# A change to a kernel

A Trainium2 kernel in Tile. Each change is traced through the code before it is run; then its result is given, and at the end why.

## The inputs

From the reference program:

~~~python
D_MODEL = 1024
BATCH = 1
SEQ = 1024
DEPTH = 1
DEC_BATCH = 1
DEC_SEQ = 256
PAST_LEN = 128
F32 = jnp.float32
N_MIXERS = 4
EXPAND = 2
E_WIDTH = EXPAND * D_MODEL
NORM_EPS = 1e-6
CHUNK = 64
HG_DK = 128
HG_HEADS = E_WIDTH // HG_DK
HG_DV = E_WIDTH // HG_HEADS
HY_EMB = 33
HY_BANDS = (HY_EMB - 1) // 2
HY_FH = 64
HY_INNER = 2
HY_SHORT = 3
HY_FAST_DECAY = 0.3
HY_SLOW_DECAY = 1.5
HY_TARGET = 1e-2
HY_FILTER_SCALE = 0.05
RT_HEADS = 4
RT_QK = D_MODEL
RT_DK = RT_QK // RT_HEADS
RT_DV = E_WIDTH // RT_HEADS
RT_ROPE_BASE = 10000.0
LRU_CONV = 4
LRU_BLOCKS = 16
LRU_BS = E_WIDTH // LRU_BLOCKS
LRU_C = 8.0
N_HG = len(range(0, DEPTH, N_MIXERS))
N_HY = len(range(1, DEPTH, N_MIXERS))
N_RT = len(range(2, DEPTH, N_MIXERS))
N_LRU = len(range(3, DEPTH, N_MIXERS))
kernel_name = 'hybrid_bidir_interleaved_encoder'
~~~

The reference program's inputs, by name, type and shape:

~~~text
x_prompt: float32 [1, 1024, 1024]
x_sample: float32 [1, 256, 1024]
c_prompt: float32 [1, 1024]
c_sample: float32 [1, 1024]
ada_w: float32 [1, 1024, 3072]
ada_b: float32 [1, 3072]
norm_g: float32 [1, 1024]
final_g: float32 [1024]
hg_lb: float32 [2, 2048]
hg_w_in: float32 [1, 1024, 10240]
hg_norm_g: float32 [1, 128]
hg_w_out: float32 [1, 2048, 1024]
hy_w_in: float32 [0, 1024, 8192]
hy_b_in: float32 [0, 8192]
hy_conv_w: float32 [0, 3, 6144]
hy_conv_b: float32 [0, 6144]
hy_f_w1: float32 [0, 33, 64]
hy_f_b1: float32 [0, 64]
hy_f_w2: float32 [0, 2, 64, 64]
hy_f_b2: float32 [0, 2, 64]
hy_f_wout: float32 [0, 64, 4096]
hy_f_freq: float32 [0, 64]
hy_skip: float32 [0, 2048]
hy_w_out: float32 [0, 2048, 1024]
rt_w_in: float32 [0, 1024, 6144]
rt_gn_g: float32 [0, 2048]
rt_w_out: float32 [0, 2048, 1024]
lru_w_in: float32 [0, 1024, 4096]
lru_conv_w: float32 [0, 4, 2048]
lru_conv_b: float32 [0, 2048]
lru_gate_w: float32 [0, 2, 2, 16, 128, 128]
lru_gate_b: float32 [0, 2, 2, 2048]
lru_lambda: float32 [0, 2, 2048]
lru_w_out: float32 [0, 2048, 1024]
~~~

## The kernel

This version passes the check below.

~~~python
import itertools
from contextlib import ExitStack
import concourse.bass as bass
import concourse.tile as tile
from concourse import bass_utils, mybir
from concourse.masks import make_identity
from concourse._compat import with_exitstack
F32 = mybir.dt.float32
F32R = mybir.dt.float32r
BF16 = mybir.dt.bfloat16
U32 = mybir.dt.uint32
AF = mybir.ActivationFunctionType
ALU = mybir.AluOpType
PE = mybir.EngineType.PE
PSUM = bass.MemoryType.PSUM
DRAM = bass.MemoryType.DRAM
P = 128
D = 1024
KT = D // P
E = 2048
NH = 16
TP = 1024
TS = 256
T = TP + TS
NT = T // P
C = 64
EPS = 1e-6
SEGS = ((0, 512), (512, 512), (1024, 256))
HP = 400
LAG = (2.0, 7.0)
PACE = (1.3, 0.98)
LAG_LAST = 3.0
PACE_LAST = 0.8
PACE_TAIL = 0.9
LEAD = 5
FIRST = (0, 8)
LAST = (7, 9)
@with_exitstack
def kernel_body(
    ctx: ExitStack,
    tc: tile.TileContext,
    x_prompt: bass.AP,
    x_sample: bass.AP,
    c_prompt: bass.AP,
    c_sample: bass.AP,
    ada_w: bass.AP,
    ada_b: bass.AP,
    norm_g: bass.AP,
    final_g: bass.AP,
    hg_lb: bass.AP,
    hg_w_in: bass.AP,
    hg_norm_g: bass.AP,
    hg_w_out: bass.AP,
    y_prompt: bass.AP,
    y_sample: bass.AP,
):
    nc = tc.nc
    pe, act, dve, pool, sp = nc.tensor, nc.scalar, nc.vector, nc.gpsimd, nc.sync
    w_in = hg_w_in[0].rearrange("(k p) n -> p k n", p=P)
    xs = [x_prompt[0, j * P:(j + 1) * P, :] for j in range(TP // P)] + \
         [x_sample[0, j * P:(j + 1) * P, :] for j in range(TS // P)]
    ys = [y_prompt[0, j * P:(j + 1) * P, :] for j in range(TP // P)] + \
         [y_sample[0, j * P:(j + 1) * P, :] for j in range(TS // P)]
    const = ctx.enter_context(tc.tile_pool(name="const", bufs=1))
    dram = ctx.enter_context(tc.tile_pool(name="dram", bufs=1, space=DRAM))
    ps = ctx.enter_context(tc.tile_pool(name="ps", bufs=1, space=PSUM))
    u_dram = dram.tile([P, NH - 1, T], F32, name="u_dram")
    u_last = dram.tile([P, 1, T], F32, name="u_last")
    gate_dram = dram.tile([2, D], F32, name="gate_dram")
    def pj_bank(name):
        return ps.tile([P, 512], F32, tag="pj", bufs=3, name=name)
    def tu_bank(name):
        return ps.tile([P, 512], F32, tag="tu", bufs=2, name=name)
    ident = const.tile([P, P], F32, name="ident")
    make_identity(nc, ident)
    eps_t = const.tile([P, 1], F32, name="eps_t")
    pool.memset(eps_t, EPS)
    ones_r = const.tile([P, P], F32R, name="ones_r")
    dve.memset(ones_r.bitcast(F32), 1.0 / P)
    lbT = const.tile([P, 2 * NH + 1], F32, name="lbT")
    f_scale = const.tile([P, NH], F32, name="f_scale")
    f_bias = const.tile([P, NH], F32, name="f_bias")
    k_bias = const.tile([P, NH], F32, name="k_bias")
    k_scale = const.tile([P, NH], F32, name="k_scale")
    ng_half = const.tile([P, 1], F32, name="ng_half")
    mod = const.tile([P, 2 * KT, 2], F32, name="mod")
    csT = const.tile([P, KT, 32], F32, name="csT")
    wp = tc.alloc_tile_pool(name="wp", bufs=1, side="right")
    hpool = tc.alloc_tile_pool(name="hpool", bufs=1, side="right")
    h_hi = [hpool.tile([P, KT, sl], F32R, name=f"h_hi{i}") for i, (_, sl) in enumerate(SEGS)]
    h_lo = [hpool.tile([P, KT, sl], F32R, name=f"h_lo{i}") for i, (_, sl) in enumerate(SEGS)]
    def load_w(src, name):
        raw = wp.tile([P, 1024], F32, tag="raw", bufs=2, name=f"{name}_r")
        a, b = src.shape[1], src.shape[2]
        sp.dma_start(raw.rearrange("p (a b) -> p a b", a=a), src)
        hi = wp.tile([P, 1024], F32R, tag="whi", bufs=3, name=f"{name}_h")
        lo = wp.tile([P, 1024], F32R, tag="wlo", bufs=3, name=f"{name}_l")
        act.copy(hi, raw)
        pool.tensor_tensor(lo, raw, hi.bitcast(F32), ALU.subtract)
        return (hi.rearrange("p (a b) -> p a b", a=a), lo.rearrange("p (a b) -> p a b", a=a))
    order = []
    for e in range(NH):
        order += [("q", e), ("ff", e)]
        if e % 2 == 0:
            order.append(("v", e))
        order += [("fb", e), ("z", e)]
    col = {"q": 0, "ff": E, "fb": 2 * E, "z": 4 * E}
    ready = {}
    def fetch(i):
        if i >= len(order):
            return
        kind, e = order[i]
        if kind == "v":
            ready[i] = [load_w(w_in[:, 4 * j:4 * j + 4, 3 * E + e * P:3 * E + (e + 2) * P],
                               f"wv{e}_{j}") for j in range(2)]
        else:
            c = col[kind] + e * P
            ready[i] = load_w(w_in[:, :, c:c + P], f"w{kind}{e}")
    p0 = tc.alloc_tile_pool(name="p0", bufs=1)
    crow = p0.tile([2, D], F32, name="crow")
    sp.dma_start(crow[0:1], c_prompt)
    sp.dma_start(crow[1:2], c_sample)
    aws = []
    for k in range(KT):
        aw = p0.tile([P, 2 * D], F32, tag="aw", bufs=4, name=f"aw{k}")
        sp.dma_start(aw, ada_w[0, k * P:(k + 1) * P, :2 * D])
        aws.append(aw)
        if k == 0:
            lbrow = p0.tile([2 * NH + 1, P], F32, name="lbrow")
            sp.dma_start(lbrow[:2 * NH], hg_lb.rearrange("l (h p) -> (l h) p", p=P))
            sp.dma_start(lbrow[2 * NH:], hg_norm_g)
            abn = p0.tile([24, P], F32, name="abn")
            sp.dma_start(abn[:16], ada_b[0, :2 * D].rearrange("(a p) -> a p", p=P))
            sp.dma_start(abn[16:], norm_g.rearrange("o (a p) -> (o a) p", p=P))
    pool.memset(csT, 0.0)
    cs_ps = tu_bank("cs_ps")
    for k in range(KT):
        pe.transpose(cs_ps[:, 2 * k:2 * k + 2], crow[:, k * P:(k + 1) * P], ident[:2, :2])
    act.activation(csT[:, :, 0:2], cs_ps[:, :2 * KT].rearrange("p (k c) -> p k c", c=2), AF.Silu)
    lb_ps = tu_bank("lb_ps")
    pe.transpose(lb_ps[:, :2 * NH + 1], lbrow, ident[:2 * NH + 1, :2 * NH + 1])
    pe.transpose(lb_ps[:, 64:88], abn, ident[:24, :24])
    dve.tensor_copy(lbT, lb_ps[:, :2 * NH + 1])
    abT = p0.tile([P, 24, 1], F32, name="abT")
    dve.tensor_copy(abT, lb_ps[:, 64:88].unsqueeze(2))
    mod_acc = pj_bank("mod_acc")
    for k in range(KT):
        for j in range(4):
            pe.matmul(mod_acc[32 * j:32 * j + 32, :], csT[:, k, :], aws[k][:, j * 512:(j + 1) * 512],
                      start=k == 0, stop=k == KT - 1)
    mrow = p0.tile([P, 512], F32, name="mrow")
    dve.tensor_copy(mrow, mod_acc)
    mod_ps = tu_bank("mod_ps")
    for c in range(4):
        pe.transpose(mod_ps[:, c * P:(c + 1) * P], mrow[:, c * P:(c + 1) * P], ident)
    mod4 = mod.rearrange("p (j c) r -> p c j r", c=4)
    dve.tensor_copy(mod4, mod_ps.rearrange("p (c j r) -> p c j r", c=4, r=32)[:, :, :, 0:2])
    dve.tensor_tensor(mod, mod, abT[:, :16].broadcast_to([P, 16, 2]), ALU.add)
    dve.tensor_scalar_add(mod[:, KT:], mod[:, KT:], 1.0)
    dve.tensor_tensor(mod[:, KT:], mod[:, KT:], abT[:, 16:].broadcast_to([P, KT, 2]), ALU.mult)
    xp_bank = itertools.cycle((("sc", 2), ("sc", 2), ("tu", 2), ("tu", 2), ("ob", 1)))
    def load_x(si):
        s0, sl = SEGS[si]
        grp = 0 if s0 < TP else 1
        xt = []
        for j in range(s0 // P, (s0 + sl) // P):
            xj = p0.tile([P, D], F32, tag="xj", bufs=7, name=f"xj{j}")
            sp.dma_start(xj, xs[j])
            sq = p0.tile([P, D], F32, tag="sq", bufs=1, name=f"sq{j}")
            ssum = p0.tile([P, 1], F32, tag="ssum", bufs=4, name=f"ssum{j}")
            act.activation(sq, xj, AF.Square, accum_out=ssum)
            rst = p0.tile([P, 1], F32, tag="rst", bufs=4, name=f"rst{j}")
            act.activation(rst, ssum, AF.Sqrt, bias=eps_t, scale=1.0 / D)
            dve.reciprocal(rst, rst)
            dve.tensor_scalar_mul(xj, xj, rst)
            xt.append(xj)
        for k in range(KT):
            tag, bufs = next(xp_bank)
            xp = ps.tile([P, 512], F32, tag=tag, bufs=bufs, name=f"xp{si}_{k}")
            for i, xj in enumerate(xt):
                pe.transpose(xp[:, i * P:(i + 1) * P], xj[:, k * P:(k + 1) * P], ident)
            hv = p0.tile([P, 512], F32, tag="hv", bufs=3, name=f"hv{si}_{k}")
            act.activation(hv[:, :sl], xp[:, :sl], AF.Identity,
                           bias=mod[:, k, grp:grp + 1], scale=mod[:, KT + k, grp:grp + 1])
            hi = h_hi[si][:, k, :]
            dve.tensor_copy(hi, hv[:, :sl])
            (dve if k % 2 else pool).tensor_tensor(h_lo[si][:, k, :], hv[:, :sl],
                                                   hi.bitcast(F32), ALU.subtract)
    for si in range(3):
        load_x(si)
        if si < 2:
            fetch(si)
    def gate_rows():
        aws, acc = {}, []
        def load(k):
            aws[k] = wp.tile([P, 1024], F32, tag="raw", bufs=2, name=f"awg{k}")
            sp.dma_start(aws[k], ada_w[0, k * P:(k + 1) * P, 2 * D:])
        def step(k):
            if k == 0:
                acc.append(pj_bank("gacc"))
            for j in range(4):
                pe.matmul(acc[0][32 * j:32 * j + 32, :256], csT[:, k, :], aws[k][:, j * 256:(j + 1) * 256],
                          start=k == 0, stop=k == KT - 1)
            if k < KT - 1:
                load(k + 1)
                return
            grow = pp.tile([P, 512], F32, tag="kt", bufs=2, name="grow")
            gb_ = grow[:, 256:]
            dve.memset(gb_, 0.0)
            for j in range(4):
                for c in range(2):
                    sp.dma_start(gb_[32 * j + c:32 * j + c + 1],
                                 ada_b[:, 2 * D + j * 256:2 * D + (j + 1) * 256])
            dve.tensor_tensor(grow[:, :256], gb_, acc[0][:, :256], ALU.add)
            for j in range(4):
                sp.dma_start(gate_dram[:, j * 256:(j + 1) * 256], grow[32 * j:32 * j + 2, :256])
        load(0)
        return [lambda k=k: step(k) for k in range(KT)]
    e0 = p0.tile([P, NH], F32, name="e0")
    e1 = p0.tile([P, NH], F32, name="e1")
    mx = p0.tile([P, NH], F32, name="mx")
    dve.tensor_tensor(mx, lbT[:, :NH], lbT[:, NH:2 * NH], ALU.max)
    dve.tensor_tensor(e0, lbT[:, :NH], mx, ALU.subtract)
    dve.tensor_tensor(e1, lbT[:, NH:2 * NH], mx, ALU.subtract)
    act.activation(e0, e0, AF.Exp)
    act.activation(e1, e1, AF.Exp)
    dve.tensor_tensor(e1, e1, e0, ALU.add)
    dve.reciprocal(e1, e1)
    dve.tensor_tensor(e0, e0, e1, ALU.mult)
    dve.tensor_scalar(f_scale, e0, -0.5, 0.5, ALU.mult, ALU.add)
    dve.tensor_tensor(f_bias, e0, f_scale, ALU.add)
    dve.tensor_scalar_mul(k_bias, f_scale, 0.5)
    dve.tensor_scalar_mul(k_scale, f_scale, -0.5)
    dve.tensor_scalar_mul(ng_half, lbT[:, 2 * NH:2 * NH + 1], 0.5)
    p0.release()
    pp = tc.alloc_tile_pool(name="pp", bufs=1)
    reset = pp.tile([P, 512], BF16, name="reset")
    pool.memset(reset, 1.0)
    pool.memset(reset.rearrange("p (n c) -> p n c", c=C)[:, :, 0:1], 0.0)
    m_fw = pp.tile([P, P], F32, name="m_fw")
    m_bw = pp.tile([P, P], F32, name="m_bw")
    pool.memset(m_fw, 1.0)
    pool.memset(m_bw, 1.0)
    pool.affine_select(m_fw, m_fw, pattern=[[1, P]], compare_op=ALU.is_ge, fill=0.0,
                       base=0, channel_multiplier=-1)
    pool.affine_select(m_bw, m_bw, pattern=[[-1, P]], compare_op=ALU.is_ge, fill=0.0,
                       base=0, channel_multiplier=1)
    a_bw = pp.tile([P, 4, P], F32, name="a_bw")
    pool.memset(a_bw, 0.0)
    def t4(tag, bufs, name, si, dt=F32):
        w = SEGS[si][1]
        return pp.tile([P, w], dt, tag=f"{tag}_{w}", bufs=bufs[0] if w == 512 else bufs[1], name=name)
    def chunks(t):
        return t.rearrange("p (n c) -> p n c", c=C)
    def halves(t):
        return t.rearrange("p (n a c) -> p n a c", a=2, c=C)
    v_t, g_t, k_t, q_t, z_t = {}, {}, {}, {}, {}
    f_t, dec_t, a_t, s_t = {}, {}, {}, {}
    def evac_gate(d):
        def f(e, si, acc):
            g = t4("g", (6, 3), f"g{e}_{d}_{si}", si)
            ins = act.activation(g, acc, AF.Tanh, scale=0.5)
            k = t4("k", (3, 2), f"k{e}_{d}_{si}", si)
            pool.tensor_scalar(k, g, k_scale[:, e:e + 1], k_bias[:, e:e + 1], ALU.mult, ALU.add)
            g_t[e, d, si], k_t[e, d, si] = g, k
            return ins
        return f
    def evac_silu(tag, dst):
        def f(e, si, acc):
            t = t4(tag, (3, 1) if tag == "q" else (2, 1), f"{tag}{e}_{si}", si)
            ins = act.activation(t, acc, AF.Tanh, scale=0.5)
            dve.scalar_tensor_tensor(t, t, 1.0, acc, ALU.add, ALU.mult)
            dst[e, si] = t
            return ins
        return f
    evac = {"q": evac_silu("q", q_t), "z": evac_silu("z", z_t), "ff": evac_gate(0), "fb": evac_gate(1)}
    seg_order = {"q": (0, 1, 2), "z": (1, 0, 2), "ff": (0, 1, 2), "fb": (1, 0, 2)}
    def project(kind, e, w, segs):
        hi, lo = w
        for si in segs:
            s0, sl = SEGS[si]
            acc = pj_bank(f"p{kind}{e}_{si}")
            n = 0
            for k in range(KT):
                for a, h in ((hi, h_hi), (hi, h_lo), (lo, h_hi)):
                    pe.matmul(acc[:, :sl], a[:, k, :], h[si][:, k, :],
                              start=n == 0, stop=n == 3 * KT - 1)
                    n += 1
                if k == KT - 1:
                    with tc.high_priority(offset=HP):
                        last = evac[kind](e, si, acc[:, :sl])
                yield 0.65 * sl / 512
        if kind in ("ff", "fb") and (len(segs) == 3 or segs == (2,)):
            with tc.issue_after(last.ins):
                gates(e, 0 if kind == "ff" else 1)
    def project_v(e, w):
        for t in range(NT):
            acc = pj_bank(f"pv{e}_{t}")
            si = min(t // 4, 2)
            c = slice(t * P - SEGS[si][0], (t + 1) * P - SEGS[si][0])
            n = 0
            for k in range(KT):
                hi, lo = w[k // 4]
                for h, a in ((h_hi, hi), (h_hi, lo), (h_lo, hi)):
                    pe.matmul(acc[:, :2 * P], h[si][:, k, c], a[:, k % 4, :],
                              start=n == 0, stop=n == 3 * KT - 1)
                    n += 1
                if k == KT - 1:
                    with tc.high_priority(offset=HP):
                        v = pp.tile([P, 2 * P], F32, tag="v", bufs=11, name=f"vt{e}_{t}")
                        dve.tensor_copy(v, acc[:, :2 * P])
                        v_t[e, t] = v[:, :P]
                        v_t[e + 1, t] = v[:, P:]
                yield 0.33
    def gates(e, d):
        for si in seg_order["ff" if d == 0 else "fb"]:
            g = g_t[e, d, si]
            act.activation(g, g, AF.Ln, bias=f_bias[:, e:e + 1], scale=f_scale[:, e:e + 1])
        mid, last = (32, 63) if d == 0 else (31, 0)
        ca, cb = (0, 1) if d == 0 else (1, 0)
        for si in seg_order["ff" if d == 0 else "fb"]:
            s0, sl = SEGS[si]
            nb, nch = sl // P, sl // C
            g, k, q = g_t[e, d, si], k_t.pop((e, d, si)), q_t[e, si]
            gs = g if d == 0 else g[:, ::-1]
            dve.tensor_tensor_scan(gs, reset[:, :sl], gs, 0.0, ALU.mult, ALU.add)
            qe = t4("qe", (2, 2), f"qe{e}_{d}_{si}", si)
            ke = t4("ke", (2, 2), f"ke{e}_{d}_{si}", si)
            ku = t4("ku", (2, 2), f"ku{e}_{d}_{si}", si)
            xx = t4("xx", (2, 2), f"xx{e}_{d}_{si}", si)
            g3 = chunks(g)
            dve.tensor_tensor(chunks(qe), g3, g3[:, :, mid:mid + 1].broadcast_to([P, nch, C]), ALU.subtract)
            dve.tensor_tensor(chunks(ku), g3[:, :, last:last + 1].broadcast_to([P, nch, C]), g3, ALU.subtract)
            act.activation(ke, qe, AF.Exp, scale=-1.0)
            act.activation(qe, qe, AF.Exp)
            act.activation(ku, ku, AF.Exp)
            act.activation(g, g, AF.Exp)
            g4, q4, k4, u4, x4 = (halves(t) for t in (g, q, k, ku, xx))
            dec = pp.tile([P, nb, 2, 1], F32, tag="dec", bufs=4, name=f"dec{e}_{d}_{si}")
            dve.tensor_copy(dec, g4[:, :, :, last:last + 1])
            ds_ = pp.tile([P, nb], F32, tag="decs", bufs=8, name=f"decs{e}_{d}_{si}")
            dve.tensor_tensor(ds_, dec[:, :, 0, 0], dec[:, :, 1, 0], ALU.mult)
            dec_t[e, d, si] = ds_
            dve.tensor_tensor(ke, ke, k, ALU.mult)
            dve.tensor_tensor(qe, qe, q, ALU.mult)
            dve.tensor_tensor(x4[:, :, ca], u4[:, :, ca], k4[:, :, ca], ALU.mult)
            dve.tensor_tensor(u4[:, :, cb], u4[:, :, cb], k4[:, :, cb], ALU.mult)
            pool.tensor_tensor(u4[:, :, ca], x4[:, :, ca], dec[:, :, cb].broadcast_to([P, nb, C]), ALU.mult)
            dve.tensor_tensor(x4[:, :, cb], g4[:, :, cb], q4[:, :, cb], ALU.mult)
            dve.tensor_tensor(g4[:, :, ca], g4[:, :, ca], q4[:, :, ca], ALU.mult)
            pool.tensor_tensor(g4[:, :, cb], x4[:, :, cb], dec[:, :, ca].broadcast_to([P, nb, C]), ALU.mult)
            f_t[e, d, si] = (qe, ke, ku, x4)
    def attention(e):
        kts = {}
        def used(d, si):
            b0 = SEGS[si][0] // P
            return [(b, b - b0) for b in range(b0, b0 + SEGS[si][1] // P) if b not in (LAST, FIRST)[d]]
        def keys(d, si):
            ku = f_t[e, d, si][2]
            bl = used(d, si)
            tp = tu_bank(f"kt{e}_{d}_{si}")
            for b, i in bl:
                c = slice(i * P, (i + 1) * P)
                pe.transpose(tp[:, c], ku[:, c], ident)
            kt = pp.tile([P, 512], F32, tag="kt", bufs=2, name=f"kts{e}_{d}_{si}")
            c = slice(bl[0][1] * P, (bl[-1][1] + 1) * P)
            dve.tensor_copy(kt[:, c], tp[:, c])
            kts[d, si] = kt
        def states(d, si):
            kt = kts[d, si]
            bl = used(d, si)
            up = tu_bank(f"up{e}_{d}_{si}")
            for b, i in bl if d == 0 else bl[::-1]:
                c = slice(i * P, (i + 1) * P)
                pe.matmul(up[:, c], kt[:, c], v_t[e, b], start=True, stop=True)
            for b, i in bl if d == 0 else bl[::-1]:
                c = slice(i * P, (i + 1) * P)
                s = pp.tile([P, P], F32, tag=f"s{d}", bufs=8, name=f"s{e}_{d}_{b}")
                if b in (FIRST, LAST)[d]:
                    dve.tensor_copy(s, up[:, c])
                else:
                    dve.scalar_tensor_tensor(s, s_t[d, b], dec_t[e, d, si][:, i:i + 1], up[:, c],
                                             ALU.mult, ALU.add)
                s_t[d, b + (1, -1)[d]] = s
        def scores(d, si):
            qe, ke, _, x4 = f_t[e, d, si]
            nb = SEGS[si][1] // P
            ca, cb = (0, 1) if d == 0 else (1, 0)
            sps = ps.tile([P, 4, P], F32, tag="sc", bufs=2, name=f"sc{e}_{d}_{si}")
            for i in range(nb):
                for c in range(2):
                    o = i * P + c * C
                    pe.matmul(sps[c * C:(c + 1) * C, i, c * C:(c + 1) * C],
                              ke[:, o:o + C], qe[:, o:o + C], start=True, stop=True)
                pe.matmul(sps[ca * C:(ca + 1) * C, i, cb * C:(cb + 1) * C],
                          x4[:, i, ca], x4[:, i, cb], start=True, stop=True)
            mshape = [P, nb, P]
            if d == 0:
                dve.memset(sps[32:64, :nb, 0:32], 0.0)
                dve.memset(sps[64:128, :nb, 0:64], 0.0)
                dve.memset(sps[96:128, :nb, 64:96], 0.0)
                a_t[si] = t4("aa", (2, 1), f"aa{e}_{si}", si)
                pool.memset(a_t[si], 0.0)
                dve.copy_predicated(a_t[si].rearrange("p (n c) -> p n c", c=P),
                                    m_fw.bitcast(U32).unsqueeze(1).broadcast_to(mshape), sps[:, :nb])
            else:
                dve.memset(sps[0:32, :nb, 32:64], 0.0)
                dve.memset(sps[0:64, :nb, 64:128], 0.0)
                dve.memset(sps[64:96, :nb, 96:128], 0.0)
                dve.copy_predicated(a_bw[:, :nb], m_bw.bitcast(U32).unsqueeze(1).broadcast_to(mshape),
                                    sps[:, :nb])
                pool.tensor_tensor(a_t[si].rearrange("p (n c) -> p n c", c=P),
                                   a_t[si].rearrange("p (n c) -> p n c", c=P), a_bw[:, :nb], ALU.add)
        obs, mss = {}, {}
        def out(b):
            si = min(b // 4, 2)
            s0, sl = SEGS[si]
            i = b - s0 // P
            if i == 0:
                obs[si] = ps.tile([P, 512], F32, tag="ob", bufs=1, name=f"ob{e}_{si}")
            ob = obs[si]
            c = slice(i * P, (i + 1) * P)
            ops = [(v_t[e, b], a_t[si][:, c])]
            if b not in FIRST:
                ops.append((s_t[0, b], g_t[e, 0, si][:, c]))
            if b not in LAST:
                ops.append((s_t[1, b], g_t[e, 1, si][:, c]))
            for n, (l, r) in enumerate(ops):
                pe.matmul(ob[:, c], l, r, start=n == 0, stop=n == len(ops) - 1)
            if (i + 1) * P == sl:
                sq = t4("qe", (2, 2), f"sq{e}_{si}", si)
                act.activation(sq, ob[:, :sl], AF.Square)
                sh = t4("ku", (2, 2), f"sh{e}_{si}", si, F32R)
                slo = t4("ke", (2, 2), f"sl{e}_{si}", si, F32R)
                dve.tensor_copy(sh, sq)
                dve.tensor_tensor(slo, sq, sh.bitcast(F32), ALU.subtract)
                u = t4("xx", (2, 2), f"u{e}_{si}", si)
                dve.scalar_tensor_tensor(u, ob[:, :sl], ng_half, z_t[e, si], ALU.mult, ALU.mult)
                mss[si] = (sh, slo, u, sq)
        def norm(si):
            s0, sl = SEGS[si]
            sh, slo, u, rs = mss[si]
            ms = tu_bank(f"ms{e}_{si}")
            pe.matmul(ms[:, :sl], ones_r, sh, start=True, stop=False)
            pe.matmul(ms[:, :sl], ones_r, slo, start=False, stop=True)
            act.activation(rs, ms[:, :sl], AF.Ln, bias=eps_t)
            act.activation(rs, rs, AF.Exp, scale=-0.5)
            dve.tensor_tensor(u, u, rs, ALU.mult)
            dst = u_dram[:, e, s0:s0 + sl] if e < NH - 1 else u_last[:, 0, s0:s0 + sl]
            sp.dma_start(dst, u)
        return [lambda f=f, a=a: f(*a) for f, a in (
            (keys, (0, 0)), (scores, (0, 0)), (keys, (0, 1)), (scores, (0, 1)), (states, (0, 0)),
            (keys, (0, 2)), (states, (0, 1)), (scores, (0, 2)), (states, (0, 2)),
            (keys, (1, 1)), (scores, (1, 1)), (keys, (1, 0)), (states, (1, 1)), (scores, (1, 0)),
            (out, (4,)), (out, (5,)), (out, (6,)), (out, (7,)), (keys, (1, 2)), (states, (1, 0)),
            (scores, (1, 2)), (out, (0,)), (norm, (1,)), (out, (1,)), (out, (2,)), (out, (3,)),
            (states, (1, 2)), (out, (8,)), (norm, (0,)), (out, (9,)))], lambda: norm(2)
    def pace_of(e):
        return PACE_LAST if e == NH - 1 else PACE[e % 2]
    def piece(todo):
        with tc.high_priority(offset=HP):
            todo.pop(0)()
    HALF = NH // 2
    wo_h, wo_l, ub, y_acc = {}, {}, {}, {}
    def load_wo(pl, e):
        wo_h[e] = pl.tile([P, D], F32R, name=f"wo_h{e}")
        wo_l[e] = pl.tile([P, D], F32R, name=f"wo_l{e}")
        raw = pa.tile([P, D], F32, tag="wraw", bufs=2, name=f"wo{e}_r")
        sp.dma_start(raw, hg_w_out[0, e * P:(e + 1) * P, :])
        act.copy(wo_h[e], raw)
        (pool if e % 3 == 2 else dve).tensor_tensor(wo_l[e], raw, wo_h[e].bitcast(F32), ALU.subtract)
    def load_u(j, half):
        pl, bufs = (pb, 2) if half else (pa, 3)
        ur = pa.tile([P, HALF, P], F32, tag="ur", bufs=3, name=f"ur{j}_{half}")
        uh = pl.tile([P, HALF, P], F32R, tag="uh", bufs=bufs, name=f"uh{j}_{half}")
        ul = pl.tile([P, HALF, P], F32R, tag="ul", bufs=bufs, name=f"ul{j}_{half}")
        c = slice(j * P, (j + 1) * P)
        if half:
            sp.dma_start(ur[:, :HALF - 1], u_dram[:, HALF:, c])
            sp.dma_start(ur[:, HALF - 1:], u_last[:, :, c])
        else:
            sp.dma_start(ur, u_dram[:, :HALF, c])
        act.copy(uh, ur)
        dve.tensor_tensor(ul, ur, uh.bitcast(F32), ALU.subtract)
        ub[j, half] = (uh, ul)
    y_tags = ("pj", "pj", "pj", "sc", "sc", "ob", "tu", "tu")
    y_bufs = {"pj": 3, "tu": 2, "sc": 2, "ob": 1}
    def y_bank(j, n):
        if (j, n) not in y_acc:
            tag = y_tags[(2 * j + n) % 8]
            y_acc[j, n] = ps.tile([P, 512], F32, tag=tag, bufs=y_bufs[tag], name=f"y{j}_{n}")
        return y_acc[j, n]
    def y_mm(j, ns, e):
        uh, ul = ub[j, e // HALF]
        for u, w, first, last in ((uh, wo_h, True, False), (uh, wo_l, False, False), (ul, wo_h, False, True)):
            for n in ns:
                pe.matmul(y_bank(j, n), u[:, e % HALF, :], w[e][:, n * 512:(n + 1) * 512],
                          start=first and e == 0, stop=last and e == NH - 1)
    def y_ahead():
        for e in range(HALF):
            for j, n in ((0, 0), (0, 1), (1, 0)):
                y_mm(j, (n,), e)
                yield 0.65
    with tc.manual_schedule(engines={PE}):
        todo, held, extra = [], None, []
        credit, credit2, owner = 0.0, 0.0, 0
        for i, (kind, e) in enumerate(order):
            if i == 0:
                continue
            w = ready.pop(i)
            if i == 1:
                wq = ready.pop(0)
                gen = itertools.chain(*[project(kd, 0, ww, (si,)) for si in range(3)
                                        for kd, ww in (("q", wq), ("ff", w))])
            elif kind == "v":
                gen = project_v(e, w)
            else:
                gen = project(kind, e, w, seg_order[kind])
            fetch(i + 1)
            if (kind, e) == ("q", 1):
                extra = gate_rows()
            pace = pace_of(owner)
            for dt in gen:
                credit += dt
                credit2 += dt
                if todo and credit >= pace:
                    piece(todo)
                    credit -= pace
                if extra and credit2 >= 4.0:
                    extra.pop(0)()
                    credit2 = 0.0
            if kind == "fb":
                while todo:
                    piece(todo)
                todo, late = attention(e)
                if held:
                    todo.insert(3, held)
                held = late
                owner = e
                credit = pace_of(e) - (LAG_LAST if e == NH - 1 else LAG[e % 2])
        hpool.release()
        wp.release()
        pa = tc.alloc_tile_pool(name="pa", bufs=1, side="right", reuse_waits="tile")
        load_u(0, 0)
        load_wo(pa, 0)
        load_wo(pa, 1)
        load_u(1, 0)
        for e in range(2, HALF):
            load_wo(pa, e)
        load_u(2, 0)
        todo.append(held)
        for _ in range(LEAD):
            piece(todo)
        credit = 0.0
        for dt in y_ahead():
            credit += dt
            if todo and credit >= PACE_TAIL:
                piece(todo)
                credit -= PACE_TAIL
        while todo:
            piece(todo)
        pp.release()
        pb = tc.alloc_tile_pool(name="pb", bufs=1, reuse_waits="tile")
        for e in range(HALF, NH):
            load_wo(pb, e)
        load_u(0, 1)
        load_u(1, 1)
        fg = pb.tile([P, D], F32, name="fg")
        sp.dma_start(fg, final_g.partition_broadcast(P))
        gb = pb.tile([P, D], F32, name="gb")
        for e in range(HALF):
            y_mm(1, (1,), e)
        for e in range(HALF):
            y_mm(2, (0, 1), e)
        for j in range(NT):
            if j in FIRST:
                sp.dma_start(gb, gate_dram[FIRST.index(j), :].partition_broadcast(P))
            xj = pa.tile([P, D], F32, tag="wraw", bufs=2, name=f"xj2_{j}")
            sp.dma_start(xj, xs[j])
            if j + 3 < NT:
                load_u(j + 3, 0)
            if j < NT - 1:
                for e in range(HALF if j < 3 else 0, NH):
                    y_mm(j, (0, 1), e)
            else:
                for n in range(2):
                    for e in range(NH):
                        y_mm(j, (n,), e)
            if j + 2 < NT:
                load_u(j + 2, 1)
            yt = pb.tile([P, D], F32, tag="yt", bufs=1, name=f"yt{j}")
            ssum = pb.tile([P, 2], F32, tag="ssum2", bufs=2, name=f"ssum2_{j}")
            for n in range(2):
                c = slice(n * 512, (n + 1) * 512)
                dve.tensor_tensor(yt[:, c], y_bank(j, n), gb[:, c], ALU.mult)
                dve.tensor_tensor(yt[:, c], yt[:, c], xj[:, c], ALU.add)
                act.activation(y_bank(j, n), yt[:, c], AF.Square, accum_out=ssum[:, n:n + 1])
            rst = pb.tile([P, 1], F32, tag="rst2", bufs=2, name=f"rst2_{j}")
            dve.tensor_tensor(rst, ssum[:, 0:1], ssum[:, 1:2], ALU.add)
            act.activation(rst, rst, AF.Sqrt, bias=eps_t, scale=1.0 / D)
            dve.reciprocal(rst, rst)
            for n in range(2):
                c = slice(n * 512, (n + 1) * 512)
                dve.scalar_tensor_tensor(yt[:, c], yt[:, c], rst, fg[:, c], ALU.mult, ALU.mult)
                sp.dma_start(ys[j][:, c], yt[:, c])
        pb.release()
        pa.release()
_INS = ['x_prompt', 'x_sample', 'c_prompt', 'c_sample', 'ada_w', 'ada_b', 'norm_g', 'final_g',
        'hg_lb', 'hg_w_in', 'hg_norm_g', 'hg_w_out']
_OUTS = [((1, TP, D), 'float32'), ((1, TS, D), 'float32')]
def kernel(**inputs):
    import numpy as _np
    import concourse.bacc as _bacc
    import concourse.tile as _tile
    from concourse import mybir as _mybir
    from concourse.bass_utils import run_bass_kernel_spmd as _run
    nc = _bacc.Bacc("TRN2", target_bir_lowering=False, num_devices=1)
    arrays, args = {}, []
    for name in _INS:
        a = _np.ascontiguousarray(inputs[name])
        arrays[f"in_{name}_dram"] = a
        args.append(nc.dram_tensor(f"in_{name}_dram", a.shape, _mybir.dt.from_np(a.dtype), kind="ExternalInput").ap())
    for i, (shape, dtype) in enumerate(_OUTS):
        dt = _mybir.dt.from_np(_np.dtype(dtype))
        args.append(nc.dram_tensor(f"out_{i}_dram", shape, dt, kind="ExternalOutput").ap())
    with _tile.TileContext(nc) as tc:
        kernel_body(tc, *args)
    r = _run(nc, [arrays], core_ids=[0])
    return tuple(r.results[0][f"out_{i}_dram"] for i in range(len(_OUTS)))
~~~

## The check

Each version is built for the chip and then run in the instruction-level simulator with its race detector on. The run must end, and the outputs must be finite and agree with the reference within bounds. A version can fail by a data race, a semaphore race, a deadlock, NaN or inf, wrong values, a read of memory that it has not written, or a refusal by the build. The simulator fills memory that was never written with NaN and refuses most reads of bytes that still belong to an earlier tile. Tile gives a tile its slot at its first write; tiles of one tag take their slots in the order in which the code first writes them, while other ready work may be reordered; a deadlock over slots is found when the kernel is built.

## Change 1, to the kernel above

~~~diff
--- before.py
+++ after.py
@@ -27,8 +27,8 @@
 EPS = 1e-6
 SEGS = ((0, 512), (512, 512), (1024, 256))
 HP = 400
-LAG = (2.0, 7.0)
-PACE = (1.3, 0.98)
+LAG = (2.0,7.0)
+PACE = (1.3,0.98)
 LAG_LAST = 3.0
 PACE_LAST = 0.8
 PACE_TAIL = 0.9
@@ -100,10 +100,10 @@
         return (hi.rearrange("p (a b) -> p a b", a=a), lo.rearrange("p (a b) -> p a b", a=a))
     order = []
     for e in range(NH):
-        order += [("q", e), ("ff", e)]
         if e % 2 == 0:
-            order.append(("v", e))
-        order += [("fb", e), ("z", e)]
+            order += [("q", e), ("ff", e), ("v", e), ("fb", e), ("z", e)]
+        else:
+            order += [("ff", e), ("q", e), ("fb", e), ("z", e)]
     col = {"q": 0, "ff": E, "fb": 2 * E, "z": 4 * E}
     ready = {}
     def fetch(i):
@@ -290,6 +290,8 @@
                     with tc.high_priority(offset=HP):
                         last = evac[kind](e, si, acc[:, :sl])
                 yield 0.65 * sl / 512
+            if kind == "q" and (e, 0, si) in f_t:
+                queries(e, 0, si)
         if kind in ("ff", "fb") and (len(segs) == 3 or segs == (2,)):
             with tc.issue_after(last.ins):
                 gates(e, 0 if kind == "ff" else 1)
@@ -321,7 +323,7 @@
         for si in seg_order["ff" if d == 0 else "fb"]:
             s0, sl = SEGS[si]
             nb, nch = sl // P, sl // C
-            g, k, q = g_t[e, d, si], k_t.pop((e, d, si)), q_t[e, si]
+            g, k = g_t[e, d, si], k_t.pop((e, d, si))
             gs = g if d == 0 else g[:, ::-1]
             dve.tensor_tensor_scan(gs, reset[:, :sl], gs, 0.0, ALU.mult, ALU.add)
             qe = t4("qe", (2, 2), f"qe{e}_{d}_{si}", si)
@@ -335,21 +337,29 @@
             act.activation(qe, qe, AF.Exp)
             act.activation(ku, ku, AF.Exp)
             act.activation(g, g, AF.Exp)
-            g4, q4, k4, u4, x4 = (halves(t) for t in (g, q, k, ku, xx))
+            g4, k4, u4, x4 = (halves(t) for t in (g, k, ku, xx))
             dec = pp.tile([P, nb, 2, 1], F32, tag="dec", bufs=4, name=f"dec{e}_{d}_{si}")
             dve.tensor_copy(dec, g4[:, :, :, last:last + 1])
             ds_ = pp.tile([P, nb], F32, tag="decs", bufs=8, name=f"decs{e}_{d}_{si}")
             dve.tensor_tensor(ds_, dec[:, :, 0, 0], dec[:, :, 1, 0], ALU.mult)
             dec_t[e, d, si] = ds_
+            dve.tensor_tensor(x4[:, :, ca], u4[:, :, ca], k4[:, :, ca], ALU.mult)
+            pool.tensor_tensor(u4[:, :, ca], x4[:, :, ca], dec[:, :, cb].broadcast_to([P, nb, C]), ALU.mult)
+            dve.tensor_tensor(u4[:, :, cb], u4[:, :, cb], k4[:, :, cb], ALU.mult)
             dve.tensor_tensor(ke, ke, k, ALU.mult)
-            dve.tensor_tensor(qe, qe, q, ALU.mult)
-            dve.tensor_tensor(x4[:, :, ca], u4[:, :, ca], k4[:, :, ca], ALU.mult)
-            dve.tensor_tensor(u4[:, :, cb], u4[:, :, cb], k4[:, :, cb], ALU.mult)
-            pool.tensor_tensor(u4[:, :, ca], x4[:, :, ca], dec[:, :, cb].broadcast_to([P, nb, C]), ALU.mult)
-            dve.tensor_tensor(x4[:, :, cb], g4[:, :, cb], q4[:, :, cb], ALU.mult)
-            dve.tensor_tensor(g4[:, :, ca], g4[:, :, ca], q4[:, :, ca], ALU.mult)
-            pool.tensor_tensor(g4[:, :, cb], x4[:, :, cb], dec[:, :, ca].broadcast_to([P, nb, C]), ALU.mult)
-            f_t[e, d, si] = (qe, ke, ku, x4)
+            f_t[e, d, si] = (qe, ke, ku, x4, dec)
+            if (e, si) in q_t:
+                queries(e, d, si)
+    def queries(e, d, si):
+        nb = SEGS[si][1] // P
+        ca, cb = (0, 1) if d == 0 else (1, 0)
+        qe, _, _, x4, dec = f_t[e, d, si]
+        q, g4 = q_t[e, si], halves(g_t[e, d, si])
+        q4 = halves(q)
+        dve.tensor_tensor(x4[:, :, cb], g4[:, :, cb], q4[:, :, cb], ALU.mult)
+        pool.tensor_tensor(g4[:, :, cb], x4[:, :, cb], dec[:, :, ca].broadcast_to([P, nb, C]), ALU.mult)
+        dve.tensor_tensor(g4[:, :, ca], g4[:, :, ca], q4[:, :, ca], ALU.mult)
+        dve.tensor_tensor(qe, qe, q, ALU.mult)
     def attention(e):
         kts = {}
         def used(d, si):
@@ -383,7 +393,7 @@
                                              ALU.mult, ALU.add)
                 s_t[d, b + (1, -1)[d]] = s
         def scores(d, si):
-            qe, ke, _, x4 = f_t[e, d, si]
+            qe, ke, _, x4, _ = f_t[e, d, si]
             nb = SEGS[si][1] // P
             ca, cb = (0, 1) if d == 0 else (1, 0)
             sps = ps.tile([P, 4, P], F32, tag="sc", bufs=2, name=f"sc{e}_{d}_{si}")
@@ -445,7 +455,7 @@
             pe.matmul(ms[:, :sl], ones_r, slo, start=False, stop=True)
             act.activation(rs, ms[:, :sl], AF.Ln, bias=eps_t)
             act.activation(rs, rs, AF.Exp, scale=-0.5)
-            dve.tensor_tensor(u, u, rs, ALU.mult)
+            pool.tensor_tensor(u, u, rs, ALU.mult)
             dst = u_dram[:, e, s0:s0 + sl] if e < NH - 1 else u_last[:, 0, s0:s0 + sl]
             sp.dma_start(dst, u)
         return [lambda f=f, a=a: f(*a) for f, a in (
@@ -517,7 +527,7 @@
             else:
                 gen = project(kind, e, w, seg_order[kind])
             fetch(i + 1)
-            if (kind, e) == ("q", 1):
+            if (kind, e) == ("ff", 1):
                 extra = gate_rows()
             pace = pace_of(owner)
             for dt in gen:
~~~

### Trace

1. The diff, in order:
- LAG and PACE: whitespace only; the values stay (2.0, 7.0) and (1.3, 0.98).
- `order`: odd heads become ff, q, fb, z. Even heads keep q, ff, v, fb, z.
- `project`: after each q segment, calls `queries(e, 0, si)` if `f_t` holds that key.
- `gates`: no longer reads q. Key products are reordered, `f_t` becomes a 5-tuple with `dec`, and `queries` is called only when q exists. Tags: g, k, qe, ke, ku, xx, dec, decs.
- `queries`: new, on DVE and Pool over g, q, xx, dec and qe.
- `scores`: unpacks five values.
- `norm`: the final multiply moves from DVE to Pool.
- `gate_rows` is triggered at ("ff", 1).

2. Names first. `f_t[e, d, si][2]` in `keys` is still ku. `scores` unpacks `qe, ke, _, x4, _`. `queries` is a closure in `kernel_body`, defined before any generator is run. For even e, during the q projection `(e, 0, si) in f_t` is false, because gates(e,0) runs only after ff; `gates` then finds q in `q_t`. For odd e the ff gates skip it and the q projection calls it. At d=1 q is present for all heads. Each of the 96 (e, d, si) triples gets exactly one call.

3. Arithmetic. `x4[:, :, cb]` is written from g and q, and g's cb half is then overwritten from x4 times dec[ca]. Then g's ca half is multiplied by q, and qe by q. The old code formed the same products. The ku part still writes x4[ca] from u4[ca] and k4[ca], and then u4[ca] from x4[ca] and dec[cb]. Values agree.

4. Engine legality. `pool.tensor_tensor(u, u, rs, ALU.mult)`: u is a pp tile, and rs is `sq`, also a pp tile, so both are in SBUF. The Trainium skill says GpSimd cannot touch PSUM; here it touches none. The operands of `queries` are all SBUF.

5. dec, 4 buffers. Odd head: gates(e,0) writes three dec tiles, held until `queries` during q. Then gates(e,1) writes three more. The fourth slot is free, and the others come free once the q projection's `queries` have run, which PE reaches without needing the later dec tiles. No stall.

6. Does moving ff forward alter how many attention pieces precede gates(e+1, 0)? A projection yields 8 × 0.65 + 8 × 0.65 + 8 × 0.325 = 13.0 units. After fb(e), e even, `credit = pace_of(e) - LAG[0]` = 1.3 − 2.0 = −0.7, and a piece pops at each 1.3. Piece n pops when t ≥ 2.0 + 1.3(n − 1).

Before the change, gates(e+1, 0) followed z(e), q(e+1) and ff(e+1): 39 units. Piece 29 pops at 38.4, so 29 pieces were out. Now it follows z(e) and ff(e+1): 26 units. Piece 19 pops at 25.4 and piece 20 only at 26.7, so 19 pieces are out.

7. The list for even e > 0, with `held` inserted at index 3: 1 keys00, 2 scores00, 3 keys01, 4 held, 5 scores01, 6 states00, 7 keys02, 8 states01, 9 scores02, 10 states02, 11 keys11, 12 scores11, 13 keys10, 14 states11, 15 scores10, 16–19 out 4–7, 20 keys12, 21 states10, 22 scores12, 23 out0, 24 norm1, 25–27 out 1–3, 28 states12, 29 out8, 30 norm0, 31 out9. For e = 0, `held` is None, so everything after the third moves up by one: out7 is piece 18 and out3 is piece 26. Either way out7 lies before gates(e+1, 0) and out3 now lies after it. Before the change out3 lay before it.

8. What does out3 allocate? At `(i + 1) * P == sl` it writes `sq = t4("qe", (2, 2), ...)`, plus sh in ku, slo in ke and u in xx. For width 512 that is tag `qe_512` with 2 slots. First writes of `qe_512` in code order around heads 0 and 1:
 - qe0_1_1, qe0_1_0 (gates(0,1))
 - sq0_1 (out7)
 - qe1_0_0, qe1_0_1 (gates(1,0))
 - sq0_0 (out3)

9. Running the slots. qe0_1_1 is freed by scores(1,1) and qe0_1_0 by scores(1,0), both already popped. sq0_1 takes one slot, qe1_0_0 the other. sq0_1 is released after norm(1) of head 0, whose matmuls need only sh and slo of segment 1, so qe1_0_1 then gets its slot. Both slots now hold head 1's qe tiles. sq0_0 must wait for one of them.

10. When does qe1_0_0 come free? Its last reader is `pe.matmul(sps[...], ke[:, o:o + C], qe[:, o:o + C], ...)` in scores(0,0) of head 1. That piece belongs to attention(1), which is created only after fb(1), after `while todo: piece(todo)` has flushed head 0's list. So on PE, placed under `tc.manual_schedule(engines={PE})`, norm(0) of head 0 precedes scores(0,0) of head 1.

norm(0) reads `sh`, copied from sq0_0. The cycle is: sq0_0 waits for a qe slot; the slot waits for head 1's scores(0,0) (or scores(0,1)); these come behind norm(0) on PE; norm(0) waits for sq0_0. ke, ku and xx, also two slots at width 512, have the same pattern: slo0_0, sh0_0 and u0_0 come behind head 1's tiles.

11. Could priority save it? Pieces run in `tc.high_priority(offset=HP)`, which would let ACT's Square go ahead of other ready work. But first writes of one tag follow code order, and qe1_0_0 and qe1_0_1 are written in the code before sq0_0. `issue_after(last.ins)` adds only further ordering to the gates. Priority does not break the cycle.

12. Would width 256 have had the same problem already? There sq0_2 (out9) came after qe1_0_2 even before the change. Two slots: qe0_1_2 is freed by scores(1,2) of head 0, so sq0_2 takes that slot while qe1_0_2 holds the other. Only one of head 1's tiles is live there, which accounts for the old version running with 29 pieces done while 19 is fatal at width 512.

13. Odd owners: LAG 7.0, PACE 0.98; the next even head still has z, q, ff = 39 units, enough for (39 − 7)/0.98 + 1 ≈ 33 pieces, so all 31 pop before gates. Only the even-to-odd handover is affected, first at heads 0 and 1.

14. `gate_rows` at ("ff", 1) loads into `raw` and uses a `kt` tile; it comes at the same list position, i = 5, as q1 did. It does not bear on the cycle.

15. Weighing: arithmetic, names and engine legality hold. The slot cycle on `qe_512` depends on fixed piece counts and on PE's fixed order, so it arises on every schedule. The forecast is a deadlock over slots, found when the kernel is built.

Verdict before the run: it deadlocks (chance of passing: 6 in 100).

### Result

The version deadlocked.

~~~text
DeadlockException: Deadlock detected!
Tile aa1_2_2244 (needed by I-2245, InstMemset from kernel.py::413) is waiting for a slot of tag 'aa_256' of pool 'pp' (bufs=1); all of that tag's slots are held by aa0_2_1375.
Tile aa2_0_3144 (needed by I-3145, InstMemset from kernel.py::413) is waiting for a slot of tag 'aa_512' of pool 'pp' (bufs=2); all of that tag's slots are held by aa1_0_2116, aa1_1_2167.
Tile sq0_0_1770 (needed by I-1771, InstActivation from kernel.py::442) is waiting for a slot of tag 'qe_512' of pool 'pp' (bufs=2); all of that tag's slots are held by qe1_0_0_1604, qe1_0_1_1623.
Tile ob0_2_1811 (needed by I-1812, InstMatmult from kernel.py::439) is waiting for a slot of tag 'ob' of pool 'ps' (bufs=1); all of that tag's slots are held by ob0_0_1713.
Tile wq2_r_2043 (needed by I-2044, InstDMACopy from kernel.py::95) is waiting for a slot of tag 'raw' of pool 'wp' (bufs=2); all of that tag's slots are held by awg6_1795, awg7_1873.
If the tiles on a line above must be live at the same time, raise bufs= for their tag or give some of them another tag.
  line 636, in kernel: with _tile.TileContext(nc) as tc:
~~~

## Trying a fix

Steps 6 to 10 found this fault: sq0_0_1770, the Square of out3, waits for qe_512, whose bufs=2 are held by qe1_0_0_1604 and qe1_0_1_1623. The aa, ob and raw lines follow. Even owners must place out3 within 26 units, so the pace is mended.

~~~diff
--- before.py
+++ after.py
@@ -29,5 +29,5 @@
 HP = 400
 LAG = (2.0,7.0)
-PACE = (1.3,0.98)
+PACE = (0.85,0.98)
 LAG_LAST = 3.0
 PACE_LAST = 0.8
~~~

Piece 29 is due at 2.0 + 28 × 0.85 = 25.8 units, so 29 pieces precede the early gates, as in the passing version. sq0_0 then comes before both qe tiles of head 1, and likewise for ke, ku and xx. Segment 1's out7 is due far later than z's first 5.2 units, so its z tile exists. SBUF and PSUM totals stay unchanged. The remaining risk is a second slot cycle around the delayed queries, which hold dec, though four slots seem enough. Chance of passing: 88 in 100.

The patched version passed the check.

The run confirms that 29 paced pieces before `gates(1, 0)` remove the slot cycle; it was not run on a chip. The patch cures the fault and keeps the early `ff`. It gives up spread: little of head 0's attention is left to interleave with `q` of head 1. "Even owners must place out3 within 26 units" is too strong: own tags for `sq`, `sh`, `slo` and `u` in `out` are another place to mend, if SBUF has room for them.

## Why change 1 failed

The rule that decides the case is that first writes of one tag follow code order, so a tile written later in the code cannot take a slot ahead of an earlier one; it comes from the stated check. Before the change, 39 units of pacing placed out3 ahead of `gates(1, 0)`, which protected these lines, although no line of the code states that distance.

On a chip. The build stops while the instructions are being ordered, so no program exists and nothing reaches a chip.

The trace in hindsight. Steps 6 to 10 decided it, and they hold. Step 10 closes the cycle through norm(0), a true dependence, but leaves out the single `ob` slot, through which PE is held earlier, at out(8): the `ob` line of the message names a matmul into ob0_2, the tile that out(8) writes first. The doubts about `dec` and arithmetic could not be tested while the build stopped; the patched version keeps those lines and passed the check.

To carry over. When projections are reordered in a kernel that interleaves paced pieces with them, recount how many pieces precede each gate stage, and check for each shared tag that no earlier head's tile is now first written after tiles of the next head that fill all of the tag's slots and whose readers PE issues later than work that waits for the earlier head's tile.
